# A change to a kernel

A Trainium2 kernel in Tile for eight cores. Each change is traced through the code before it is run; then its result is given, and at the end why.

## The inputs

From the reference program:

~~~python
D_MODEL = 1024
BATCH = 1
SEQ = 1024
DEPTH = 1
CONV_DIM = D_MODEL
CONV_KERNEL = 31
POOL_DIM = D_MODEL
POOL_WINDOWS = (2, 4, 8, 16)
N_POOL_GROUPS = len(POOL_WINDOWS)
POOL_GROUP_DIM = POOL_DIM // N_POOL_GROUPS
POOL_OUT_GROUP_DIM = D_MODEL // N_POOL_GROUPS
D_FF = 2816
FFN_KERNEL = 3
IN_COLS = 2 * CONV_DIM + POOL_DIM + 2 * D_MODEL
EPS = 1e-6
kernel_name = "hybrid_gated_conformer_pool_block"
_drawn_inputs = setup_float32
def setup_float32(seed: int = 0) -> dict:
    key = jax.random.key(0)
    ks = jax.random.split(key, 20)
    f32 = jnp.float32
    nrm = lambda k, shape: jax.random.normal(k, shape, f32)
    L, D = DEPTH, D_MODEL
    return {
        "x": nrm(ks[0], (BATCH, SEQ, D)),
        "w_in": nrm(ks[1], (L, D, IN_COLS)) * D ** -0.5,
        "b_in": nrm(ks[2], (L, IN_COLS)) * 0.02,
        "conv_dw_w": nrm(ks[3], (L, CONV_KERNEL, CONV_DIM)) * CONV_KERNEL ** -0.5,
        "conv_dw_b": nrm(ks[4], (L, CONV_DIM)) * 0.02,
        "conv_ln_g": 1.0 + 0.05 * nrm(ks[5], (L, CONV_DIM)),
        "conv_ln_b": 0.02 * nrm(ks[6], (L, CONV_DIM)),
        "conv_w_out": nrm(ks[7], (L, CONV_DIM, D)) * CONV_DIM ** -0.5,
        "pool_w": nrm(ks[8], (L, N_POOL_GROUPS, POOL_GROUP_DIM, POOL_OUT_GROUP_DIM)) * POOL_GROUP_DIM ** -0.5,
        "pool_scale": 1.0 + 0.05 * nrm(ks[9], (L, D)),
        "mix_w_out": nrm(ks[10], (L, D, D)) * D ** -0.5,
        "norm_mix": 1.0 + 0.05 * nrm(ks[11], (L, D)),
        "ffn_w_up": nrm(ks[12], (L, D, 2 * D_FF)) * D ** -0.5,
        "ffn_dw_w": nrm(ks[13], (L, FFN_KERNEL, 2 * D_FF)) * FFN_KERNEL ** -0.5,
        "ffn_dw_b": nrm(ks[14], (L, 2 * D_FF)) * 0.02,
        "ffn_w_down": nrm(ks[15], (L, D_FF, D)) * D_FF ** -0.5,
        "norm_ffn": 1.0 + 0.05 * nrm(ks[16], (L, D)),
        "norm_final": 1.0 + 0.05 * nrm(ks[17], (D,)),
    }
def setup_float32(seed=0):
    import zlib
    import numpy as np
    out = dict(_drawn_inputs(seed))
    spreads = {}
    factors = {'b_in': 6.445,
     'conv_dw_b': 4.413,
     'conv_ln_g': 2.858,
     'conv_ln_b': 8.0,
     'ffn_dw_b': 4.066,
     'pool_scale': 3.492,
     'norm_ffn': 2.711}
    for name, (base, spread) in spreads.items():
        noise = np.random.default_rng([zlib.crc32(name.encode()), seed]).standard_normal(out[name].shape)
        drawn = base * np.exp(spread * noise) if base else spread * noise
        out[name] = __import__('jax').numpy.asarray(drawn.astype(out[name].dtype))
    for name, factor in factors.items():
        out[name] = (out[name] * factor).astype(out[name].dtype)
    return out
def setup_inputs():
    return {k: jnp.asarray(v).astype(jnp.bfloat16) for k, v in setup_float32(0).items()}
~~~

## The kernel

This version passes the check below.

~~~python
import concourse.bass as bass
from concourse import mybir
from concourse.libnrt import CoreAddress, get_dma_mask_from_physical, logical_to_physical_core_id
BF = mybir.dt.bfloat16
F32 = mybir.dt.float32
ACT = mybir.ActivationFunctionType
ALU = mybir.AluOpType
ENG = mybir.EngineType
GROUPS = [list(range(8))]
EPS = 1e-6
T = 1024
D = 1024
KW = 31
NS = 34
FM = 256
FX = 384
F0X = 2048
XS = 640
F = 2816
KG = [(0,), (1,), (2, 3), (4, 5), (6, 7)]
XG = [[(0, 4), (1, 5), (2, 6, 3, 7)], [(0, 4, 1, 5), (2, 6, 3, 7)]]
XI = [{k: (g, ks.index(k)) for g, ks in enumerate(gs) for k in ks} for gs in XG]
XK = [0, 4, 1, 5, 2, 6, 3, 7]
KI = {k: (g, ks.index(k)) for g, ks in enumerate(KG) for k in ks}
MESH = ("core_a", "core_b", "hbm")
def input_shard_spec():
    return {
        "conv_dw_w": (None, None, MESH),
        "conv_dw_b": (None, MESH),
    }
def kernel(tc, ins, outs):
    with (
        tc.sbuf_pool(name="sb", bufs=1) as sb,
        tc.sbuf_pool(name="wk", bufs=2) as wk,
        tc.manual_schedule(),
    ):
        with tc.psum_pool(name="pacc", bufs=1) as pacc, tc.psum_pool(name="ps", bufs=5) as psp:
            _body(tc, tc.nc, ins, outs[0], sb, wk, psp, pacc)
def _body(tc, nc, ins, out, sb, wk, psp, pacc):
    def bank(shape, name, dt=F32):
        return psp.tile(shape, dt, tag="ps", name=name)
    epsx = sb.tile([128, 2], F32, name="epsx")
    nc.vector.memset(epsx[:, 0:1], D * EPS)
    nc.vector.memset(epsx[:, 1:2], EPS)
    dum = sb.tile([128, 8], F32, name="dum")
    def preload(func, col, src=None):
        src = epsx[:, 0:1] if src is None else src
        p = src.shape[0]
        nc.scalar.activation(dum[0:p, col:col + 1], src, func, scale=0.0, bias=epsx[0:p, 0:1])
    xo = sb.tile([128, D], BF, name="xo")
    w_in = ins["w_in"][0].rearrange("(k p) n -> p k n", p=128)
    w_own = [sb.tile([128, 8, 128], BF, name=f"wown{j}") for j in range(3)]
    va1 = sb.tile([6, 128], BF, name="va1")
    b3 = ins["b_in"][0, 0:3072].rearrange("(j r p) -> j r p", r=8, p=128)
    b2 = ins["b_in"][0, 3072:5120].rearrange("(r j p) -> r j p", r=8, p=128)
    for arm in tc.SwitchCoreId([ENG.SP], n=128):
        rank = arm.logical % 8
        nc.sync.dma_start(out=xo[:], in_=ins["x"][0, 128 * rank:128 * rank + 128, :])
        for j in (1, 0):
            c = 128 * rank + 1024 * j
            nc.sync.dma_start(out=w_own[j][:], in_=w_in[:, :, c:c + 128])
        nc.sync.dma_start(out=va1[0:3, :], in_=b3[:, rank, :])
        nc.sync.dma_start(out=va1[3:5, :], in_=b2[rank, :, :])
        nc.sync.dma_start(out=va1[5:6, :], in_=ins["conv_dw_b"][:])
    va0 = sb.tile([8, 128], BF, name="va0")
    nc.scalar.dma_start(out=va0[:], in_=ins["norm_mix"][0].rearrange("(k p) -> k p", p=128))
    cw = sb.tile([KW, 128], BF, name="cw")
    nc.scalar.dma_start(out=cw[:], in_=ins["conv_dw_w"][0])
    preload(ACT.Sqrt, 0)
    wz = sb.tile([128, 512], BF, name="wz")
    nc.vector.memset(wz[:], 0.0)
    def keep_warm(n, name):
        pw = bank([128, 512], name)
        for _ in range(n):
            nc.tensor.matmul(pw[:], lhsT=wz[:, 0:128], rhs=wz[:], start=True, stop=True)
    keep_warm(7, "ps_k0")
    pid_s = nc.sync.partition_id()
    par_s = pid_s % 2
    def load_w(j):
        nc.sync.dma_start(out=w_own[j][:], in_=w_in[:, :, bass.ds(pid_s * 128 + j * 1024, 128)])
    ident = sb.tile([128, 128], BF, name="ident")
    nc.gpsimd.memset(ident[:], 0.0)
    nc.gpsimd.affine_select(
        out=ident[:], in_=ident[:], compare_op=ALU.not_equal, fill=1.0, base=0,
        pattern=[[-1, 128]], channel_multiplier=1,
    )
    ident32 = sb.tile([128, 128], BF, name="ident32")
    nc.vector.tensor_scalar_mul(ident32[:], ident[:], 32.0)
    identp = sb.tile([128, 128], BF, name="identp")
    nc.vector.tensor_scalar_mul(
        identp[:].rearrange("p (s q m) -> p s q m", s=2, q=4),
        ident[:].rearrange("p (s m q) -> p s q m", s=2, q=4), 32.0,
    )
    hT = [sb.tile([128, 8, len(ks), 128], BF, name=f"hT{g}", tag=f"hT{g}") for g, ks in enumerate(KG)]
    u4 = sb.tile([128, 4, 264], BF, name="u4")
    nc.gpsimd.memset(u4[:, :, 0:8], 0.0)
    snd_p = sb.tile([128, 8, 2, 80], BF, name="snd_p")
    snd_u = sb.tile([128, 8, 128], BF, name="snd_u")
    snd_g = sb.tile([128, 8, 2, 128], BF, name="snd_g", tag="go1")
    rcv_p = sb.tile([128, 8, 2, 80], BF, name="rcv_p")
    rcv_u = sb.tile([128, 8, 128], BF, name="rcv_u")
    rcv_g = sb.tile([128, 8, 2, 128], BF, name="rcv_g", tag="pa1")
    nc.gpsimd.memset(snd_p[:, 0, 0, 0:16], 0.0)
    et = sb.tile([128, 4, NS, 32], BF, name="et", tag="et")
    va_t = sb.tile([128, 8], F32, name="va_t")
    va_b = sb.tile([128, 6], F32, name="va_b")
    va_q = sb.tile([128, 4, 2], F32, name="va_q")
    va_r = sb.tile([6, 4, 4, 32], BF, name="va_r")
    def to_columns(dst, src, n):
        pt = bank([128, 64], "ps_t", BF)
        nc.tensor.transpose(pt[:, 0:n], src[0:n, :], ident[0:n, 0:n])
        nc.vector.tensor_copy(dst[:, 0:n], pt[:, 0:n])
    def norm_send(cc, src, ssum, rest, gcol, hs, dst, sems, nm, after=lambda: None):
        sr = sb.tile([128, 2], F32, name=f"sr{nm}")
        nc.scalar.activation(sr[:, 0:1], ssum, ACT.Sqrt, bias=rest)
        nc.vector.reciprocal(sr[:, 1:2], sr[:, 0:1])
        dt = sb.tile([128, 128], BF, name=f"diag{nm}")
        nc.vector.tensor_scalar_mul(dt[:], identp[:], sr[:, 1:2])
        after()
        pss = []
        for ks in KG:
            ps = bank([128, 2, 128], "ps_x")
            for i, k in enumerate(ks):
                nc.tensor.matmul(
                    ps[:, i, :], lhsT=src[:, 128 * k:128 * k + 128], rhs=dt[:], start=True, stop=True
                )
            pss.append(ps)
        for g, ks in enumerate(KG):
            for i, k in enumerate(ks):
                if g % 2 == 0:
                    nc.vector.tensor_scalar_mul(hs[g][:, i, :], pss[g][:, i, :], gcol(k))
                else:
                    nc.scalar.activation(hs[g][:, i, :], pss[g][:, i, :], ACT.Copy, scale=gcol(k))
            cc.remote_dma_broadcast_einops(
                dst[g][:], hs[g][:], remote_sem=sems[g], repeat="R p k t -> S p R k t"
            )
        for g in range(len(KG)):
            cc.wait_inc(sems[g], 16, acquire=[dst[g][:]])
    def rhs_h(k, h):
        return hT[KI[k][0]][:, 4 * h:4 * h + 4, KI[k][1], :]
    def proj(lhs, h, name, mid=None, at=0):
        ps = bank([128, 512], name)
        for k in range(8):
            if k == at and mid:
                mid()
            nc.tensor.matmul(ps[:], lhsT=lhs(k), rhs=rhs_h(k, h), start=(k == 0), stop=(k == 7))
        return ps
    def rhs_q(k, q):
        t = hT[KI[k][0]][:, :, KI[k][1], :]
        return t.rearrange("p r (s q m) -> p r s q m", s=2, q=4)[:, :, :, q, :]
    def by_phase(ps):
        return ps[:].rearrange("p (s q m) -> p s q m", s=8, q=4)
    def in_order(dst):
        return dst.rearrange("p s (m q) -> p s q m", q=4)
    def uout(g, pg, pv):
        sg = wk.tile([128, 256], BF, name="sg", tag="sg")
        nc.scalar.activation(sg[:], pg, ACT.Sigmoid, bias=va_q[:, g, 1:2])
        nc.vector.scalar_tensor_tensor(
            out=u4[:, g, 8:264], in0=pv, scalar=va_q[:, g, 0:1], in1=sg[:], op0=ALU.add, op1=ALU.mult,
        )
    cwr = sb.tile([KW, 4, 4, 32], BF, name="cwr")
    rev = sb.tile([KW, 39], BF, name="rev")
    nc.gpsimd.memset(rev[:], 0.0)
    nc.gpsimd.affine_select(
        out=rev[:], in_=rev[:], compare_op=ALU.not_equal, fill=1.0, base=-33,
        pattern=[[1, 39]], channel_multiplier=1,
    )
    mk = sb.tile([128, 32], BF, name="mk")
    nc.gpsimd.tensor_tensor(mk[:], ident[:, 0:32], ident[:, 32:64], ALU.add)
    nc.gpsimd.tensor_tensor(mk[:], mk[:], ident[:, 64:96], ALU.add)
    nc.gpsimd.tensor_tensor(mk[:], mk[:], ident[:, 96:128], ALU.add)
    def build_taps():
        ps = bank([128, 5, 41], "ps_w")
        nc.tensor.matmul(ps[:, 4, 0:6], lhsT=va1[:], rhs=ident[0:6, 0:6], start=True, stop=True)
        for g in range(4):
            nc.tensor.matmul(
                ps[:, g, 0:39], lhsT=cwr[:, g, :, :].rearrange("k q c -> k (q c)"), rhs=rev[:],
                start=True, stop=True,
            )
            nc.tensor.matmul(
                ps[:, g, 39:41], lhsT=va_r[:, g, :, :].rearrange("k q c -> k (q c)"), rhs=ident[0:6, 0:2],
                start=True, stop=True,
            )
        wt = sb.tile([128, 4, NS], F32, name="wt")
        for q in range(4):
            sl = slice(32 * q, 32 * q + 32)
            nc.vector.tensor_copy(wt[sl, :, :], ps[sl, 0:4, 3 - q:3 - q + NS])
        nc.vector.tensor_copy(va_q[:], ps[:, 0:4, 39:41])
        nc.vector.tensor_copy(va_b[:], ps[:, 4, 0:6])
        for g in range(4):
            (nc.gpsimd if g < 2 else nc.vector).tensor_tensor(
                et[:, g, :, :], mk[:].unsqueeze(1).to_broadcast([128, NS, 32]),
                wt[:, g, :].unsqueeze(2).to_broadcast([128, NS, 32]), ALU.mult,
            )
    def conv(p0, p1):
        ps = bank([128, p1 - p0, 256], "ps_c")
        for p in range(p0, p1):
            n = 9 - p // 2
            for j in range(n):
                for g in range(4):
                    nc.tensor.matmul(
                        ps[32 * g:32 * g + 32, p - p0, :], lhsT=et[:, g, 4 * j + p, :],
                        rhs=u4[:, g, 8 - j:264 - j], start=(j == 0 and p == p0), stop=(j == n - 1),
                        skip_group_check=True,
                    )
        for p in range(p0, p1):
            dst = snd_u[:].rearrange("c s (x m p) -> c p x s m", x=2, p=4)[:, p]
            src = ps[:, p - p0, :].rearrange("c (x s m) -> c x s m", x=2, s=8)
            if p % 2:
                nc.vector.tensor_scalar_add(dst, src, va_b[:, 5:6])
            else:
                nc.scalar.activation(dst, src, ACT.Identity, bias=va_b[:, 5:6])
    sums = []
    sumt = sb.tile([128, 3200], F32, name="sumt", tag="sumt")
    rcv_pf = rcv_p[:].rearrange("p r x t -> p (r x) t")
    def pool_sum(g):
        prev = sums[g - 1] if g else rcv_pf
        sh = 1 << g
        n = 16 - 4 * g
        lo = 2 * sh - 1
        o = (0, 1280, 2240, 2880)[g]
        cur = sumt[:, o:o + n * 80].rearrange("p (n t) -> p n t", n=n)
        off = 0 if g == 0 else 4
        for eng, a, b in ((nc.vector, 0, 8), (nc.gpsimd, 8, 16)) if g == 0 else ((nc.gpsimd, 0, n),):
            eng.tensor_tensor(
                cur[:, a:b, lo:80], prev[:, off + a:off + b, lo:80], prev[:, off + a:off + b, lo - sh:80 - sh], ALU.add
            )
        sums.append(cur)
    def pool_fix():
        for g in range(4):
            nc.gpsimd.tensor_tensor(
                sums[g][:, 0:3:2, 16:32], sums[g][:, 0:3:2, 16:32],
                cor[:, g, :].unsqueeze(1).to_broadcast([128, 2, 16]), ALU.mult
            )
    def pool_out(g):
        nc.vector.scalar_tensor_tensor(
            out=pooled[:, 2 * g:2 * g + 2, :].rearrange("p r (x t) -> p (r x) t", x=2),
            in0=sums[g][:, 0:4, 16:80], scalar=1.0 / (2 << g),
            in1=rcv_pf[:, 4 * g:4 * g + 4, 16:80], op0=ALU.mult, op1=ALU.subtract,
        )
    with tc.collective(
        replica_groups=GROUPS, shared_outs=[t[:] for t in hT] + [rcv_p[:], rcv_u[:], rcv_g[:]], sems=8
    ) as cc:
        ss = sb.tile([128, 4], F32, name="ss")
        junk = wk.tile([128, D], BF, name="junk", tag="junk")
        nc.scalar.activation(junk[:, 0:XS], xo[:, 0:XS], ACT.Square, accum_out=ss[:, 0:1])
        nc.vector.scalar_tensor_tensor(
            out=junk[:, XS:D], in0=xo[:, XS:D], scalar=1.0, in1=xo[:, XS:D], op0=ALU.mult, op1=ALU.mult,
            accum_out=ss[:, 1:2],
        )
        nc.vector.tensor_scalar_add(ss[:, 2:3], ss[:, 1:2], D * EPS)
        hs0 = [sb.tile([128, len(ks), 128], BF, name=f"hsa{g}", tag=f"hs{g}") for g, ks in enumerate(KG)]
        norm_send(cc, xo, ss[:, 0:1], ss[:, 2:3], lambda k: va_t[:, k:k + 1], hs0, hT, cc.sems[0:5], "a",
                  after=lambda: to_columns(va_t, va0, 8))
        preload(ACT.Sigmoid, 1, hs0[3][:, 1, 0:1])
        nc.vector.tensor_copy(
            cwr[:], cw[:].rearrange("k (g c) -> k g c", g=4).unsqueeze(2).to_broadcast([KW, 4, 4, 32])
        )
        nc.vector.tensor_copy(
            va_r[:], va1[:].rearrange("k (g c) -> k g c", g=4).unsqueeze(2).to_broadcast([6, 4, 4, 32])
        )
        identf = sb.tile([128, 128], F32, name="identf")
        nc.vector.tensor_copy(identf[:], ident[:])
        pairf = sb.tile([128, 128], F32, name="pairf")
        for i in range(2):
            nc.vector.tensor_tensor(pairf[:, 64 * i:64 * i + 64], identf[:, 0:64], identf[:, 64:128], ALU.add)
        quadf = sb.tile([128, 4, 32], F32, name="quadf")
        nc.vector.tensor_copy(quadf[:], mk[:].unsqueeze(1).to_broadcast([128, 4, 32]))
        onesm = sb.tile([128, 128], BF, name="onesm")
        nc.vector.memset(onesm[:], 1.0 / 1024.0)
        onesf = sb.tile([128, 128], F32, name="onesf")
        nc.vector.memset(onesf[:], 1.0)
        nhalf = sb.tile([128, 2], F32, name="nhalf")
        nc.vector.memset(nhalf[:], -0.5)
        corr = sb.tile([128, 8, 4, 16], F32, name="corr")
        io = sb.tile([128, 16], F32, name="io")
        nc.gpsimd.iota(io[:], pattern=[[1, 16]], base=1, channel_multiplier=0, allow_small_or_imprecise_dtypes=True)
        nc.vector.memset(corr[:], 1.0)
        for g in range(4):
            w = float(2 << g)
            nc.vector.tensor_scalar(corr[:, 0, g, :], io[:], w, 1.0 / w, op0=ALU.min, op1=ALU.mult)
        nc.vector.reciprocal(corr[:, 0, :, :], corr[:, 0, :, :])
        pid_v = nc.vector.partition_id()
        cor = sb.tile([128, 4, 16], F32, name="cor")
        nc.vector.tensor_copy(cor[:], corr[:, bass.ds(pid_v, 1), :, :].rearrange("p o g t -> p (o g) t"))
        hm4 = sb.tile([128, 4], F32, name="hm4")
        nc.vector.memset(hm4[:], 1.0)
        nc.vector.memset(hm4[:, 0:1], 0.0)
        hm = sb.tile([128, 2], F32, name="hm")
        nc.vector.tensor_copy(hm[:, 0:1], hm4[:, bass.ds(pid_v // 2, 1)])
        nc.vector.tensor_scalar(hm[:, 1:2], hm[:, 0:1], -1.0, 1.0, op0=ALU.mult, op1=ALU.add)
        keep_warm(3, "ps_k1")
        vb = sb.tile([24, 128], BF, name="vb")
        w_gab = sb.tile([128, 8, 256], BF, name="w_gab", tag="go0")
        w_p = sb.tile([128, 4, 2, 256], BF, name="w_p", tag="pa0")
        ps_b = sb.tile([128, D], BF, name="ps_b")
        w_u = sb.tile([128, 8, 2, FM], BF, name="w_u")
        vf = sb.tile([4, 2, FM + FX], BF, name="vf")
        gfr = sb.tile([128, 512], BF, name="gfr")
        xe = sb.tile([128, 512], BF, name="xe")
        xq = sb.tile([128, 2, 256], BF, name="xq")
        nc.gpsimd.tensor_copy(w_own[2][0:1, 0, 0:1], hT[1][0:1, 7, 0, 0:1])
        load_w(2)
        nc.sync.dma_start(out=w_gab[:], in_=w_in[:, :, bass.ds(pid_s * 256 + 3072, 256)])
        for i, n in enumerate(("conv_ln_g", "conv_ln_b", "norm_ffn")):
            nc.sync.dma_start(out=vb[8 * i:8 * i + 8, :], in_=ins[n][0].rearrange("(k p) -> k p", p=128))
        def load_full(t, name, parts, which):
            v = ins[name][0].rearrange("(k p) n -> p k n", p=128)
            n = 8 // parts
            for h in which:
                nc.sync.dma_start(out=t[:, n * h:n * h + n, :], in_=v[:, n * h:n * h + n, :])
        nc.sync.dma_start(out=w_p[:], in_=ins["pool_w"][0].rearrange("g (k p) n -> p g k n", p=128))
        nc.sync.dma_start(out=ps_b[:], in_=ins["pool_scale"][0:1, :].to_broadcast([128, D]))
        def load_gain():
            for e in range(2):
                nc.sync.dma_start(
                    out=gfr[64 * e:64 * e + 64, :],
                    in_=ins["norm_final"][512 * e:512 * e + 512].unsqueeze(0).to_broadcast([64, 512]),
                )
        def load_rows():
            for e in range(2):
                nc.sync.dma_start(
                    out=xe[64 * e:64 * e + 64, :],
                    in_=ins["x"][0, bass.ds(pid_s * 64, 64), 512 * e:512 * e + 512],
                )
            for c in range(4):
                nc.sync.dma_start(
                    out=xq[32 * c:32 * c + 32, :, :],
                    in_=ins["x"][0, bass.ds(pid_s * 64 + 512, 64), 256 * c:256 * c + 256].rearrange(
                        "(t b) n -> t b n", b=2
                    ),
                )
        w_o = sb.tile([128, 8, D], BF, name="w_o", tag="w_o")
        load_full(w_o, "conv_w_out", 4, range(4))
        w_m = sb.tile([128, 8, D], BF, name="w_m", tag="w_m")
        up_v = ins["ffn_w_up"][0].rearrange("(k p) n -> p k n", p=128)
        def load_up(part):
            k, j = 4 * (part // 2), part % 2
            nc.sync.dma_start(out=w_u[:, k:k + 4, j, :], in_=up_v[:, k:k + 4, bass.ds(pid_s * FM + F * j, FM)])
        def load_taps():
            for j in range(2):
                for c0, cols in ((0, bass.ds(pid_s * FM + F * j, FM)), (FM, bass.ds(par_s * FX + F0X + F * j, FX))):
                    n = FX if c0 else FM
                    nc.sync.dma_start(out=vf[0:3, j, c0:c0 + n], in_=ins["ffn_dw_w"][0, :, cols])
                    nc.sync.dma_start(out=vf[3:4, j, c0:c0 + n], in_=ins["ffn_dw_b"][:, cols])
        def load_ffn():
            for j in range(2):
                nc.sync.dma_start(out=w_x[:, :, j, :], in_=up_v[:, :, bass.ds(par_s * FX + F0X + F * j, FX)])
        pgv = [[bank([128, 2, 256], "ps_gv") for b in range(2)] for j in range(2)]
        for k in range(8):
            for j in (1, 0):
                for g in range(4):
                    for q in range(4):
                        nc.tensor.matmul(
                            pgv[j][g // 2][32 * q:32 * q + 32, g % 2, :], lhsT=w_own[j][:, k, 32 * g:32 * g + 32],
                            rhs=rhs_q(k, q), start=(k == 0 and g % 2 == 0), stop=(k == 7), skip_group_check=True,
                        )
            if k == 2:
                build_taps()
        for g in range(4):
            uout(g, pgv[1][g // 2][:, g % 2, :], pgv[0][g // 2][:, g % 2, :])
        def pool_in(h):
            pp = proj(lambda k: w_own[2][:, k, :], h, "ps_p")
            nc.scalar.activation(
                in_order(snd_p[:, :, h, 16:80]), by_phase(pp), ACT.Identity, bias=va_b[:, 2:3]
            )
        pool_in(0)
        vb_t = sb.tile([128, 24], F32, name="vb_t")
        to_columns(vb_t, vb, 24)
        vb_c = sb.tile([128, 24], BF, name="vb_c")
        nc.vector.tensor_copy(vb_c[:], vb_t[:])
        lnw = sb.tile([128, 2, 8, 128], BF, name="lnw")
        nc.gpsimd.tensor_copy(
            lnw[:].rearrange("p a k t -> p (a k) t"), vb_c[:, 0:16].unsqueeze(2).to_broadcast([128, 16, 128])
        )
        nc.vector.tensor_tensor(
            w_p[:], w_p[:],
            ps_b[:].rearrange("p (g n) -> p g n", g=4).unsqueeze(2).to_broadcast([128, 4, 2, 256]), ALU.mult,
        )
        conv(0, 2)
        conv(2, 3)
        conv(3, 4)
        nc.vector.memset(w_m[0:1, 0, 0:1], 0.0)
        load_full(w_m, "mix_w_out", 4, range(1))
        cc.remote_dma_broadcast_einops(
            rcv_u[:], snd_u[:], remote_sem=cc.sems[6], rearrange="R p S f -> S p R f"
        )
        cc.wait_inc(cc.sems[6], 16, acquire=[rcv_u[:]])
        pool_in(1)
        sq = sb.tile([128, 8, 128], BF, name="sq", tag="sq")
        nc.vector.tensor_tensor(sq[:], rcv_u[:], rcv_u[:], ALU.mult)
        nc.vector.tensor_copy(w_m[0:1, 2, 0:1], sq[0:1, 7, 127:128])
        load_full(w_m, "mix_w_out", 4, range(1, 4))
        load_rows()
        load_up(0)
        load_up(1)
        nc.vector.tensor_copy(snd_p[:, 1:8, :, 0:16], snd_p[:, 0:7, :, 64:80])
        nc.vector.tensor_copy(snd_p[:, 0, 1, 0:16], snd_p[:, 7, 0, 64:80])
        cc.remote_dma_broadcast_einops(
            rcv_p[:].rearrange("p r x t -> p r (x t)"), snd_p[:].rearrange("p s x t -> p s (x t)"),
            remote_sem=cc.sems[5], rearrange="R p S f -> S p R f",
        )
        cc.wait_inc(cc.sems[5], 16, acquire=[rcv_p[:]])
        def gab(j, h, mid=None, at=6):
            ps = proj(lambda k: w_gab[:, k, 128 * j:128 * j + 128], h, "ps_g", mid, at)
            nc.scalar.activation(
                in_order(snd_g[:, :, j, 64 * h:64 * h + 64]), by_phase(ps),
                ACT.Sigmoid, bias=va_b[:, 3 + j:4 + j],
            )
        pmean = bank([128, 128], "ps_s")
        pst = bank([128, 2], "ps_s")
        def means():
            for k in range(8):
                nc.tensor.matmul(pmean[:], lhsT=onesm[:], rhs=rcv_u[:, k, :], start=(k == 0), stop=(k == 7))
            for k in range(8):
                nc.tensor.matmul(
                    pst[:, 0:1], lhsT=rcv_u[:, k, :], rhs=onesm[:, 0:1], start=(k == 0), stop=(k == 7)
                )
        gab(0, 0, means, 2)
        cen = sb.tile([128, 8, 128], BF, name="cen")
        nc.vector.tensor_tensor(
            cen[:], rcv_u[:], pmean[:].unsqueeze(1).to_broadcast([128, 8, 128]), ALU.subtract
        )
        nc.vector.tensor_tensor(cen[:], cen[:], lnw[:, 0, :, :], ALU.mult)
        def square_sums():
            for k in range(8):
                nc.tensor.matmul(pst[:, 1:2], lhsT=sq[:, k, :], rhs=onesm[:, 0:1], start=(k == 0), stop=(k == 7))
        gab(0, 1, square_sums, 0)
        st = sb.tile([128, 6], F32, name="st")
        nc.vector.tensor_copy(st[:, 0:2], pst[:])
        nc.vector.tensor_tensor(st[:, 2:3], st[:, 0:1], st[:, 0:1], ALU.mult)
        nc.vector.tensor_tensor(st[:, 3:4], st[:, 1:2], st[:, 2:3], ALU.subtract)
        nc.vector.tensor_scalar(st[:, 3:4], st[:, 3:4], 0.0, EPS, op0=ALU.max, op1=ALU.add)
        nc.gpsimd.tensor_tensor(st[:, 4:5], st[:, 3:4], nhalf[:, 0:1], ALU.pow)
        for g in range(4):
            pool_sum(g)
        pool_fix()
        dln = sb.tile([128, 128], F32, name="dln")
        nc.vector.tensor_scalar_mul(dln[:], identf[:], st[:, 4:5])
        lnr = []
        def ln_row():
            lnr.append(bank([128, 128], "ps_l"))
            nc.tensor.matmul(lnr[0][:], lhsT=onesf[:], rhs=dln[:], start=True, stop=True)
        gab(1, 0, ln_row)
        pln = lnr[0]
        z = sb.tile([128, 8, 128], BF, name="z")
        sz = sb.tile([128, 8, 128], BF, name="sz", tag="sz")
        def silu_in(h):
            c = slice(4 * h, 4 * h + 4)
            nc.vector.tensor_tensor(
                z[:, c, :], cen[:, c, :], pln[:].unsqueeze(1).to_broadcast([128, 4, 128]), ALU.mult
            )
            nc.vector.tensor_tensor(z[:, c, :], z[:, c, :], lnw[:, 1, c, :], ALU.add)
            nc.scalar.activation(sz[:, c, :], z[:, c, :], ACT.Sigmoid)
        silu_in(0)
        silu_in(1)
        gab(1, 1)
        cc.remote_dma_broadcast_einops(
            rcv_g[:], snd_g[:], remote_sem=cc.sems[7], rearrange="R p S j f -> S p R j f"
        )
        cc.wait_inc(cc.sems[7], 16, acquire=[rcv_g[:]])
    for h in range(2):
        c = slice(4 * h, 4 * h + 4)
        nc.vector.tensor_tensor(z[:, c, :], z[:, c, :], sz[:, c, :], ALU.mult)
    pooled = sb.tile([128, 8, 128], BF, name="pooled")
    for g in range(4):
        pool_out(g)
    w_x = sb.tile([128, 8, 2, FX], BF, name="w_x", tag="sumt")
    nc.scalar.copy(w_u[0:1, 4, 0, 0:1], snd_g[0:1, 7, 1, 127:128])
    preload(ACT.Sqrt, 2, sz[:, 7, 0:1])
    load_taps()
    for part in range(2, 4):
        load_up(part)
    load_ffn()
    load_gain()
    pm = [pacc.tile([128, 512], F32, name=f"ps_m{i}") for i in range(3)]
    def acc(xh, b):
        return pm[2][:, 256 * xh:256 * xh + 256] if b else pm[xh][:, 0:256]
    def add_x(xh):
        for b in range(2):
            nc.tensor.matmul(
                acc(xh, b), lhsT=ident[:], rhs=xq[:, b, :] if xh else xe[:, 256 * b:256 * b + 256],
                start=(xh == 0), stop=False,
                skip_group_check=True,
            )
    def halves(xh, b, lhs, rhs, first=False):
        n = 32 if xh else 64
        for e in range(128 // n):
            c = 256 * e if xh else 512 * e + 256 * b
            nc.tensor.matmul(
                acc(xh, b)[n * e:n * e + n, :], lhsT=lhs[:, b:64:2] if xh else lhs, rhs=rhs(c, c + 256),
                start=first, stop=False, skip_group_check=True,
            )
    gv = rcv_g[:].rearrange("p r j t -> p (r j) t")
    mg = sb.tile([128, 8, 128], BF, name="mg")
    pa = [bank([128, 4, 128], "ps_a") for _ in range(2)]
    def conv_out(q, kh):
        for oo in range(4):
            o = 4 * q + oo
            for k in range(4 * kh, 4 * kh + 4):
                nc.tensor.matmul(
                    pa[q][:, oo, :], lhsT=w_o[:, k, 128 * o:128 * o + 128], rhs=z[:, k, :],
                    start=(k == 0 and oo == 0), stop=(k == 7), skip_group_check=True,
                )
    def gate_a(q):
        t1 = wk.tile([128, 4, 128], BF, name="t1", tag="t1")
        nc.vector.tensor_tensor(t1[:], pa[q][:], gv[:, 4 * q:4 * q + 4, :], ALU.mult)
        return t1
    def pool_mm(q):
        pb = bank([128, 4, 128], "ps_b")
        for oo in range(4):
            o = 4 * q + oo
            g = o // 2
            for k in range(2):
                nc.tensor.matmul(
                    pb[:, oo, :], lhsT=w_p[:, g, k, 128 * (o % 2):128 * (o % 2) + 128],
                    rhs=pooled[:, 2 * g + k, :], start=(k == 0), stop=(k == 1),
                )
        t2 = wk.tile([128, 4, 128], BF, name="t2", tag="t2")
        nc.vector.tensor_tensor(t2[:], pb[:], gv[:, 8 + 4 * q:12 + 4 * q, :], ALU.mult)
        return t2
    conv_out(0, 0)
    conv_out(1, 0)
    conv_out(0, 1)
    t1a = gate_a(0)
    t2a = pool_mm(0)
    nc.vector.tensor_tensor(mg[:, 0:4, :], t1a[:], t2a[:], ALU.add)
    t2b = pool_mm(1)
    conv_out(1, 1)
    t1b = gate_a(1)
    nc.vector.tensor_tensor(mg[:, 4:8, :], t1b[:], t2b[:], ALU.add)
    def mix(xh, b, ks):
        for k in ks:
            halves(
                xh, b, mg[:, k, 64 * xh:64 * xh + 64], lambda c0, c1: w_m[:, k, c0:c1], xh == 1 and b == 0 and k == 0
            )
    x1b = sb.tile([128, 2, 512], BF, name="x1b")
    s2 = sb.tile([128, 4], F32, name="s2")
    hg = [[sb.tile([128, 8, len(ks), 64], BF, name=f"hg{xh}{g}") for g, ks in enumerate(gs)] for xh, gs in enumerate(XG)]
    hs1 = [[sb.tile([128, len(ks), 64], BF, name=f"hsb{xh}{g}") for g, ks in enumerate(gs)] for xh, gs in enumerate(XG)]
    gcol = vb_t[:, 16:24].rearrange("p (e c) -> p c e", e=2)
    rr = sb.tile([128, 2, 2, 64], F32, name="rr")
    gt = sb.tile([128, 512], F32, name="gt")
    gt_h = (
        gt[:].rearrange("p (c e t) -> p c e t", c=4, e=2),
        gt[:].rearrange("p (c e t) -> p c e t", c=4, e=4),
    )
    gcol_h = (gcol, vb_t[:, 16:24].rearrange("p (e c) -> p c e", c=2))
    turned = {}
    def row_sums(xh, b, s):
        junk = wk.tile([128, 256], BF, name="junk2", tag="junk")
        nc.scalar.activation(junk[:], acc(xh, b), ACT.Square, accum_out=s[:, 2 * xh + b:2 * xh + b + 1])
    def keep_rows(xh, b):
        row_sums(xh, b, s2)
        nc.vector.tensor_copy(x1b[:, xh, 256 * b:256 * b + 256], acc(xh, b))
    def row_root(xh):
        pn = pm[xh][:, 256:320]
        for b in range(2):
            nc.tensor.matmul(
                pn[:, 32 * b:32 * b + 32] if xh else pn,
                lhsT=s2[:, 2 * xh + b:2 * xh + b + 1].to_broadcast([128, 128]),
                rhs=quadf[:, 0, :] if xh else pairf[:, 0:64],
                start=False, stop=(b == 1), skip_group_check=True,
            )
        nc.scalar.activation(rr[:, xh, 0, :], pn, ACT.Sqrt, bias=epsx[:, 1:2], scale=1.0 / D)
    def inv_root(xh):
        nc.vector.reciprocal(rr[:, xh, 1, :], rr[:, xh, 0, :])
    def turn(xh, b):
        if b == 0:
            turned[xh] = bank([128, 4, 128], "ps_x")
        for c in range(2 * b, 2 * b + 2):
            nc.tensor.matmul(
                turned[xh][:, c, :], lhsT=x1b[:, xh, 128 * c:128 * c + 128], rhs=ident[:], start=True, stop=True
            )
    def gain(xh, b):
        e = 4 if xh else 2
        gc = gcol_h[xh] if xh else gcol[:, 2 * b:2 * b + 2, :]
        nc.vector.tensor_tensor(
            gt_h[xh][:, 2 * b:2 * b + 2, :, :],
            turned[xh][:, 2 * b:2 * b + 2, :].rearrange("p c (e t) -> p c e t", e=e),
            gc.unsqueeze(3).to_broadcast([128, 2, e, 128 // e]), ALU.mult,
        )
    def send_h(cc, xh, g, s0):
        ks = XG[xh][g]
        n = len(ks)
        if xh:
            for b in range(2):
                nc.vector.tensor_tensor(
                    hs1[1][g][:].rearrange("p (c h) (t b) -> p c h b t", c=2, b=2)[:, :, :, b, :],
                    gt_h[1][:, 2 * b:2 * b + 2, g:4:2, :],
                    rr[:, 1, 1, 32 * b:32 * b + 32].unsqueeze(1).unsqueeze(1).to_broadcast([128, 2, 2, 32]), ALU.mult,
                )
        else:
            nc.vector.tensor_tensor(
                hs1[0][g][:], gt_h[0][:, ks[0]:ks[0] + n // 2, :, :].rearrange("p c e t -> p (c e) t"),
                rr[:, 0, 1, :].unsqueeze(1).to_broadcast([128, n, 64]), ALU.mult,
            )
        cc.remote_dma_broadcast_einops(
            hg[xh][g][:], hs1[xh][g][:], remote_sem=cc.sems[s0 + g], repeat="R p k t -> S p R k t"
        )
    add_x(0)
    mix(0, 0, range(4))
    mix(0, 1, range(4))
    mix(0, 0, range(4, 8))
    keep_rows(0, 0)
    mix(0, 1, range(4, 8))
    keep_rows(0, 1)
    mix(1, 0, range(4))
    hq = sb.tile([128, 8, 2, 130], BF, name="hq", tag="et")
    def up_mm(ps, j, f, h, i):
        k = XK[i]
        if h is None:
            nc.tensor.matmul(
                ps[:, 0:260], lhsT=w_x[:, k, j, 128 * f:128 * f + 128], rhs=hq[:, i, :, :].rearrange("p s t -> p (s t)"),
                start=(i == 0), stop=(i == 7),
            )
        else:
            g, c = XI[h][k]
            nc.tensor.matmul(
                ps[:], lhsT=w_u[:, k, j, 128 * f:128 * f + 128], rhs=hg[h][g][:, :, c, :],
                start=(i == 0), stop=(i == 7),
            )
    half = lambda h: [(j, f, h) for f in range(2) for j in range(2)]
    first = half(0)
    with tc.collective(replica_groups=GROUPS, shared_outs=[t[:] for ts in hg for t in ts], sems=5) as cc:
        row_root(0)
        turn(0, 0)
        gain(0, 0)
        mix(1, 1, range(2))
        turn(0, 1)
        inv_root(0)
        send_h(cc, 0, 0, 0)
        send_h(cc, 0, 1, 0)
        gain(0, 1)
        send_h(cc, 0, 2, 0)
        mix(1, 0, range(4, 8))
        add_x(1)
        keep_rows(1, 0)
        mix(1, 1, range(2, 8))
        keep_rows(1, 1)
        pt = bank([128, 10, 4], "ps_t", BF)
        vf_t = sb.tile([128, 10, 4], F32, name="vf_t")
        for f in range(5):
            for j in range(2):
                nc.tensor.transpose(pt[:, 2 * f + j, :], vf[:, j, 128 * f:128 * f + 128], ident[0:4, 0:4])
        nc.vector.tensor_copy(vf_t[:], pt[:])
        turn(1, 0)
        gain(1, 0)
        for g in range(3):
            cc.wait_inc(cc.sems[g], 16, acquire=[hg[0][g][:]])
        pss = {g: bank([128, 512], "ps_u") for g in first}
        for g in first[:2]:
            up_mm(pss[g], *g, 0)
        row_root(1)
        turn(1, 1)
        for g in first[2:]:
            up_mm(pss[g], *g, 0)
        gain(1, 1)
        inv_root(1)
        send_h(cc, 1, 0, 3)
        send_h(cc, 1, 1, 3)
        for g in range(3, 5):
            cc.wait_inc(cc.sems[g], 16, acquire=[hg[1][g - 3][:]])
    preload(ACT.Gelu_apprx_tanh, 3, rr[:, 1, 0, 0:1])
    wd_v = ins["ffn_w_down"][0, 0:F0X, :].rearrange("(r f p) n -> f p r n", f=2, p=128)
    w_d0 = [sb.tile([128, len(ks), D], BF, name=f"wd0{g}", tag=f"hT{g}") for g, ks in enumerate(KG)]
    w_d1 = sb.tile([128, 8, D], BF, name="wd1", tag="w_m")
    w_dx = sb.tile([128, 6, D], BF, name="wdx")
    nc.vector.tensor_copy(w_d0[0][0:1, 0, 0:1], hg[1][1][0:1, 7, 3, 0:1])
    for g, ks in enumerate(KG):
        nc.sync.dma_start(out=w_d0[g][:], in_=wd_v[0, :, ks[0]:ks[-1] + 1, :])
    for r in range(0, 8, 4):
        nc.sync.dma_start(out=w_d1[:, r:r + 4, :], in_=wd_v[1, :, r:r + 4, :])
    def load_wdx():
        nc.vector.tensor_copy(w_dx[0:1, 0, 0:1], act[1][0:1, 0, 7, 0:1])
        for i, off in enumerate((par_s * FX + F0X, par_s * (-FX) + (F0X + FX))):
            nc.sync.dma_start(
                out=w_dx[:, 3 * i:3 * i + 3, :],
                in_=ins["ffn_w_down"][0, bass.ds(off, FX), :].rearrange("(x p) n -> p x n", p=128),
            )
    def wd(f, r, a, b):
        if f == 0:
            return w_d0[KI[r][0]][:, KI[r][1], a:b]
        return w_d1[:, r, a:b] if f == 1 else w_dx[:, r, a:b]
    def gather_pair():
        prev, own = bass.ds((pid_v // 2 * 2 + 7) % 8, 1), bass.ds(pid_v // 2 * 2, 2)
        o = 0
        for xh in range(2):
            for g, ks in enumerate(XG[xh]):
                k = slice(o % 8, o % 8 + len(ks))
                o += len(ks)
                t = hg[xh][g]
                nc.vector.tensor_copy(
                    hq[:, k, xh, 2:130].rearrange("p k (r t) -> p r k t", r=2), t[:, own, :, :]
                )
                last = t[:, prev, :, 62:64].rearrange("p o k t -> p (o k) t")
                if xh == 0:
                    nc.vector.tensor_scalar_mul(hq[:, k, 0, 0:2], last, hm[:, 0:1])
                    nc.vector.tensor_scalar_mul(hq[:, k, 1, 0:2], t[:, 7, :, 62:64], hm[:, 1:2])
                else:
                    nc.vector.scalar_tensor_tensor(
                        out=hq[:, k, 1, 0:2], in0=last, scalar=hm[:, 0:1], in1=hq[:, k, 1, 0:2],
                        op0=ALU.mult, op1=ALU.add,
                    )
    act = [sb.tile([128, 2, 8, 64], BF, name=f"act{f}", tag=("sq", "sz")[f]) for f in range(2)]
    acts = [sb.tile([128, 2, 8, 64], BF, name=f"acts{f}", tag=("go0", "go1")[f]) for f in range(2)]
    actx = sb.tile([128, 2, 3, 2, 64], BF, name="actx", tag="u_ph")
    actl = sb.tile([128, 3, 2, 64], BF, name="actl", tag="pa1")
    actp = sb.tile([128, 3, 2, 64], BF, name="actp")
    ubt = sb.tile([128, 4 * (2 + T) + 6 * 260], BF, name="ubt", tag="w_o")
    def ub(j, f, h):
        if h is None:
            c = 4 * (2 + T) + (3 * j + f) * 260
            return ubt[:, c:c + 260]
        c = (2 * j + f) * (2 + T)
        return ubt[:, c:c + 2 + T]
    for j in range(2):
        for f in range(2):
            nc.gpsimd.memset(ub(j, f, 0)[:, 0:2], 0.0)
    def conv3(ps, j, f, h):
        row = 2 * (f + (2 if h is None else 0)) + j
        col = lambda q: vf_t[:, row, q:q + 1]
        b = ub(j, f, h)
        yt = wk.tile([128, 512], F32, name="y", tag="y", bufs=3)
        yb = wk.tile([128, 512], BF, name="yb", tag="yb", bufs=4)
        if h is None:
            y, yo = (t[:, 0:256].rearrange("p (s t) -> p s t", s=2) for t in (yt, yb))
            b = b.rearrange("p (s t) -> p s t", s=2)
            nc.scalar.copy(ub(j, f, h), ps[:, 0:260])
            src = ps[:, 0:260].rearrange("p (s t) -> p s t", s=2)[:, :, 2:130]
            taps = [b[:, :, q:q + 128] for q in range(2)]
        else:
            t0 = 512 * h
            y, yo, src = yt[:], yb[:], ps[:]
            nc.scalar.copy(b[:, t0 + 2:t0 + 514], ps[:])
            taps = [b[:, t0 + q:t0 + q + 512] for q in range(2)]
        nc.scalar.activation(y, src, ACT.Identity, scale=col(2), bias=col(3))
        nc.vector.scalar_tensor_tensor(out=y, in0=taps[1], scalar=col(1), in1=y, op0=ALU.mult, op1=ALU.add)
        nc.vector.scalar_tensor_tensor(out=yo, in0=taps[0], scalar=col(0), in1=y, op0=ALU.mult, op1=ALU.add)
        done[j, f, h] = yb
    order = first + [(j, f, None) for f in range(3) for j in range(2)] + half(1)
    done = {}
    for i in range(1, 4):
        for g in first:
            up_mm(pss[g], *g, i)
    for g in first:
        for i in range(4, 8):
            up_mm(pss[g], *g, i)
    gather_pair()
    def gelu_gate(f, h):
        n = 256 if h is None else 512
        ge = wk.tile([128, 512], BF, name="ge", tag="ge")
        nc.scalar.activation(ge[:, 0:n], done[0, f, h][:, 0:n], ACT.Gelu_apprx_tanh)
        if h is None:
            nc.vector.tensor_tensor(
                actx[:, :, f, :, :].rearrange("p d s t -> p s d t"),
                ge[:, 0:n].rearrange("p (s d t) -> p s d t", s=2, d=2),
                done[1, f, h][:, 0:n].rearrange("p (s d t) -> p s d t", s=2, d=2), ALU.mult,
            )
            return
        eng = nc.gpsimd if h == 0 else nc.vector
        eng.tensor_tensor(act[f][:, h, :, :].rearrange("p s t -> p (s t)"), ge[:], done[1, f, h][:], ALU.mult)
        cc.remote_dma_broadcast_einops(
            acts[f][:, h, :, :], act[f][:, h, :, :], remote_sem=cc.sems[2 * h + f], rearrange="R p S f -> S p R f"
        )
    def own_act(cc):
        nc.vector.tensor_copy(
            actl[:], actx[:, bass.ds(pid_v % 2, 1), :, :, :].rearrange("p o f s t -> p (o f) s t")
        )
        for f in range(2):
            cc.wait_inc(cc.sems[f], 16, acquire=[acts[f][:, 0, :, :]])
        for arm in tc.SwitchCoreId([ENG.Pool], n=128):
            rank, node = arm.logical % 8, arm.node_id_4
            peer = logical_to_physical_core_id(arm.logical - rank + (rank ^ 1), node)
            to = CoreAddress.from_physical(peer)
            cc.remote_dma(
                actp[:], actx[:, (rank ^ 1) % 2, :, :, :], remote_sem=cc.sems[4], pid=to.pnc, routing_id=to.rid,
                dma_engine_mask=get_dma_mask_from_physical(arm.pa.phys, peer),
            )
            cc.wait_inc(
                cc.sems[4], get_dma_mask_from_physical(peer, arm.pa.phys).bit_count(), acquire=[actp[:]]
            )
    s3 = sb.tile([128, 10], F32, name="s3")
    g32 = sb.tile([128, 512], BF, name="g32", tag="z")
    nc.gpsimd.tensor_scalar_mul(g32[:], gfr[:], 32.0)
    g32q = sb.tile([128, 256], BF, name="g32q")
    for c in range(4):
        p, n = slice(32 * c, 32 * c + 32), 256 * (c % 2)
        nc.gpsimd.tensor_copy(g32q[p, :], g32[p, n:n + 256])
    with tc.collective(
        replica_groups=GROUPS, shared_outs=[t[:] for t in acts] + [actp[:]], sems=5
    ) as cc:
        late = None
        for g in order:
            if g not in pss:
                pss[g] = bank([128, 512], "ps_u")
                for i in range(8):
                    up_mm(pss[g], *g, i)
            conv3(pss[g], *g)
            if late:
                gelu_gate(*late)
                if late == (1, 0):
                    load_wdx()
                if late == (2, None):
                    own_act(cc)
                late = None
            if g[0] == 1:
                late = g[1:]
        gelu_gate(*late)
        for f in range(2):
            cc.wait_inc(cc.sems[2 + f], 16, acquire=[acts[f][:, 1, :, :]])
    blocks = [(f, r) for f in range(3) for r in range(8 if f < 2 else 6)]
    def down(xh, b, which):
        for f, r in which:
            if f < 2:
                lhs = acts[f][:, xh, r, :]
            else:
                lhs = (actl if r < 3 else actp)[:, r % 3, xh, :]
            halves(xh, b, lhs, lambda c0, c1: wd(f, r, c0, c1))
    fin_a = sb.tile([128, 4, D], BF, name="fin_a", tag="w_o")
    fin_b = sb.tile([128, 2, 2, D], BF, name="fin_b", tag="w_u")
    x2g = sb.tile([128, 2, 512], F32, name="x2g", tag="pa0")
    yo = sb.tile([128, 2, 512], BF, name="yo", tag="x1b")
    rows_a = out[0, 0:512, :].rearrange("(i p) n -> p i n", p=128)
    rows_b = out[0, 512:1024, :].rearrange("(q b) n -> b q n", b=2)
    with tc.collective(replica_groups=GROUPS, shared_outs=[fin_a[:], fin_b[:]], sems=6) as cc:
        preload(ACT.Sqrt, 4, act[1][:, 1, 7, 0:1])
        cc.wait_entry_barrier(synchronizes=[fin_a[:], fin_b[:]])
        def send_out(i, own, pieces, store):
            for arm in tc.SwitchCoreId([ENG.Pool, ENG.SP] + [ENG.Activation] * (i == 2), n=128):
                rank, node = arm.logical % 8, arm.node_id_4
                first = logical_to_physical_core_id(arm.logical - rank, node)
                to = CoreAddress.from_physical(first)
                if rank or i == 1:
                    for dst, src in pieces(rank):
                        cc.remote_dma(
                            dst, src, remote_sem=cc.sems[2 * i + rank // 4], pid=to.pnc, routing_id=to.rid,
                            dma_engine_mask=get_dma_mask_from_physical(arm.pa.phys, first),
                        )
                if rank:
                    continue
                if i != 1:
                    own()
                for h, (r0, r1) in enumerate(((0 if i == 1 else 1, 4), (4, 8))):
                    arrivals = sum(
                        get_dma_mask_from_physical(
                            logical_to_physical_core_id(arm.logical + r, node), first
                        ).bit_count() for r in range(r0, r1)
                    )
                    store(h, lambda part: cc.wait_inc(
                        cc.sems[2 * i + h], arrivals * (4 if i else 2), acquire=[part]
                    ))
        def norm_a():
            rs = s3[:, 7:8]
            nc.scalar.activation(yo[:, 0, 0:256], x2g[:, 0, 0:256], ACT.Copy, scale=rs)
            nc.vector.tensor_scalar_mul(yo[:, 0, 256:512], x2g[:, 0, 256:512], rs)
            def own():
                for e in range(2):
                    nc.sync.dma_start(
                        out=rows_a[0:64, 0, 512 * e:512 * e + 512], in_=yo[64 * e:64 * e + 64, 0, :]
                    )
            def pieces(rank):
                p = 64 * (rank % 2)
                return [
                    (fin_a[p:p + 64, rank // 2, 512 * e:512 * e + 512], yo[64 * e:64 * e + 64, 0, :])
                    for e in range(2)
                ]
            def store(h, wait):
                wait(fin_a[:, 2 * h:2 * h + 2, :])
                if h == 0:
                    nc.sync.dma_start(out=rows_a[64:128, 0, :], in_=fin_a[64:128, 0, :])
                    nc.sync.dma_start(out=rows_a[:, 1, :], in_=fin_a[:, 1, :])
                else:
                    nc.sync.dma_start(out=rows_a[:, 2:4, :], in_=fin_a[:, 2:4, :])
            send_out(0, own, pieces, store)
        def norm_b(b):
            rs = s3[:, 8 + b:9 + b]
            y = yo[:, 1, 256 * b:256 * b + 256]
            x2 = x2g[:, 1, 256 * b:256 * b + 256]
            nc.scalar.activation(y[:, 0:128], x2[:, 0:128], ACT.Copy, scale=rs)
            nc.vector.tensor_scalar_mul(y[:, 128:256], x2[:, 128:256], rs)
            def own():
                for c in range(4):
                    nc.scalar.dma_start(out=rows_b[1, 0:32, 256 * c:256 * c + 256], in_=y[32 * c:32 * c + 32, :])
            def store(h, wait):
                r0 = 32 if b == 1 and h == 0 else 0
                part = fin_b[r0:128, b, h, :]
                wait(part)
                nc.sync.dma_start(out=rows_b[b, 128 * h + r0:128 * h + 128, :], in_=part)
            def pieces(rank):
                p = 32 * (rank % 4)
                return [
                    (fin_b[p:p + 32, b, rank // 4, 256 * c:256 * c + 256], y[32 * c:32 * c + 32, :])
                    for c in range(4)
                ]
            send_out(1 + b, own, pieces, store)
        def sums_out(xh, b):
            c = slice(256 * b, 256 * b + 256)
            row_sums(xh, b, s3)
            nc.vector.tensor_tensor(x2g[:, xh, c], acc(xh, b), g32q[:] if xh else g32[:, c], ALU.mult)
        def root_out(xh, b):
            i = xh + b
            pn = pm[xh][:, 320 + b:321 + b]
            for j in (b,) if xh else range(2):
                nc.tensor.matmul(
                    pn, lhsT=quadf[:].rearrange("p a c -> p (a c)") if xh else pairf[:],
                    rhs=s3[:, 2 * xh + j:2 * xh + j + 1], start=False, stop=True, skip_group_check=True,
                )
            nc.scalar.activation(s3[:, 4 + i:5 + i], pn, ACT.Sqrt, bias=epsx[:, 0:1])
            nc.vector.reciprocal(s3[:, 7 + i:8 + i], s3[:, 4 + i:5 + i])
        for b in range(2):
            down(0, b, blocks)
            sums_out(0, b)
        down(1, 0, blocks[:6])
        root_out(0, 0)
        norm_a()
        down(1, 0, blocks[6:])
        sums_out(1, 0)
        down(1, 1, blocks[:9])
        root_out(1, 0)
        norm_b(0)
        down(1, 1, blocks[9:])
        sums_out(1, 1)
        root_out(1, 1)
        norm_b(1)
~~~

## The check

Each version is built for the chip and then run in the instruction-level simulator with its race detector on. The run must end, and the outputs must be finite and agree with the reference within bounds. A version can fail by a data race, a semaphore race, a deadlock, NaN or inf, wrong values, a read of memory that it has not written, or a refusal by the build. The simulator fills memory that was never written with NaN and refuses most reads of bytes that still belong to an earlier tile. Tile gives a tile its slot at its first write; tiles of one tag take their slots in the order in which the code first writes them, while other ready work may be reordered; a deadlock over slots is found when the kernel is built.

## Change 1, to the kernel above

~~~diff
--- before.py
+++ after.py
@@ -15,7 +15,7 @@
 FM = 256
 FX = 384
 F0X = 2048
-XS = 640
+XS = 736
 F = 2816
 KG = [(0,), (1,), (2, 3), (4, 5), (6, 7)]
 XG = [[(0, 4), (1, 5), (2, 6, 3, 7)], [(0, 4, 1, 5), (2, 6, 3, 7)]]
@@ -55,7 +55,8 @@
     b2 = ins["b_in"][0, 3072:5120].rearrange("(r j p) -> r j p", r=8, p=128)
     for arm in tc.SwitchCoreId([ENG.SP], n=128):
         rank = arm.logical % 8
-        nc.sync.dma_start(out=xo[:], in_=ins["x"][0, 128 * rank:128 * rank + 128, :])
+        for c in (0, 512):
+            nc.sync.dma_start(out=xo[:, c:c + 512], in_=ins["x"][0, 128 * rank:128 * rank + 128, c:c + 512])
         for j in (1, 0):
             c = 128 * rank + 1024 * j
             nc.sync.dma_start(out=w_own[j][:], in_=w_in[:, :, c:c + 128])
@@ -243,14 +244,17 @@
     ) as cc:
         ss = sb.tile([128, 4], F32, name="ss")
         junk = wk.tile([128, D], BF, name="junk", tag="junk")
-        nc.scalar.activation(junk[:, 0:XS], xo[:, 0:XS], ACT.Square, accum_out=ss[:, 0:1])
+        for i, (a, b) in enumerate(((0, 512), (512, XS))):
+            nc.scalar.activation(junk[:, a:b], xo[:, a:b], ACT.Square, accum_out=ss[:, i:i + 1])
         nc.vector.scalar_tensor_tensor(
             out=junk[:, XS:D], in0=xo[:, XS:D], scalar=1.0, in1=xo[:, XS:D], op0=ALU.mult, op1=ALU.mult,
-            accum_out=ss[:, 1:2],
-        )
-        nc.vector.tensor_scalar_add(ss[:, 2:3], ss[:, 1:2], D * EPS)
+            accum_out=ss[:, 2:3],
+        )
+        nc.vector.scalar_tensor_tensor(
+            out=ss[:, 3:4], in0=ss[:, 2:3], scalar=D * EPS, in1=ss[:, 0:1], op0=ALU.add, op1=ALU.add
+        )
         hs0 = [sb.tile([128, len(ks), 128], BF, name=f"hsa{g}", tag=f"hs{g}") for g, ks in enumerate(KG)]
-        norm_send(cc, xo, ss[:, 0:1], ss[:, 2:3], lambda k: va_t[:, k:k + 1], hs0, hT, cc.sems[0:5], "a",
+        norm_send(cc, xo, ss[:, 1:2], ss[:, 3:4], lambda k: va_t[:, k:k + 1], hs0, hT, cc.sems[0:5], "a",
                   after=lambda: to_columns(va_t, va0, 8))
         preload(ACT.Sigmoid, 1, hs0[3][:, 1, 0:1])
         nc.vector.tensor_copy(
@@ -517,7 +521,7 @@
                     rhs=pooled[:, 2 * g + k, :], start=(k == 0), stop=(k == 1),
                 )
         t2 = wk.tile([128, 4, 128], BF, name="t2", tag="t2")
-        nc.vector.tensor_tensor(t2[:], pb[:], gv[:, 8 + 4 * q:12 + 4 * q, :], ALU.mult)
+        (nc.gpsimd if q else nc.vector).tensor_tensor(t2[:], pb[:], gv[:, 8 + 4 * q:12 + 4 * q, :], ALU.mult)
         return t2
     conv_out(0, 0)
     conv_out(1, 0)
@@ -626,7 +630,7 @@
         row_root(0)
         turn(0, 0)
         gain(0, 0)
-        mix(1, 1, range(2))
+        mix(1, 1, range(4))
         turn(0, 1)
         inv_root(0)
         send_h(cc, 0, 0, 0)
@@ -636,7 +640,7 @@
         mix(1, 0, range(4, 8))
         add_x(1)
         keep_rows(1, 0)
-        mix(1, 1, range(2, 8))
+        mix(1, 1, range(4, 8))
         keep_rows(1, 1)
         pt = bank([128, 10, 4], "ps_t", BF)
         vf_t = sb.tile([128, 10, 4], F32, name="vf_t")
@@ -827,7 +831,7 @@
         preload(ACT.Sqrt, 4, act[1][:, 1, 7, 0:1])
         cc.wait_entry_barrier(synchronizes=[fin_a[:], fin_b[:]])
         def send_out(i, own, pieces, store):
-            for arm in tc.SwitchCoreId([ENG.Pool, ENG.SP] + [ENG.Activation] * (i == 2), n=128):
+            for arm in tc.SwitchCoreId([ENG.Pool, ENG.SP], n=128):
                 rank, node = arm.logical % 8, arm.node_id_4
                 first = logical_to_physical_core_id(arm.logical - rank, node)
                 to = CoreAddress.from_physical(first)
@@ -881,7 +885,7 @@
             nc.vector.tensor_scalar_mul(y[:, 128:256], x2[:, 128:256], rs)
             def own():
                 for c in range(4):
-                    nc.scalar.dma_start(out=rows_b[1, 0:32, 256 * c:256 * c + 256], in_=y[32 * c:32 * c + 32, :])
+                    nc.sync.dma_start(out=rows_b[1, 0:32, 256 * c:256 * c + 256], in_=y[32 * c:32 * c + 32, :])
             def store(h, wait):
                 r0 = 32 if b == 1 and h == 0 else 0
                 part = fin_b[r0:128, b, h, :]
@@ -901,11 +905,13 @@
         def root_out(xh, b):
             i = xh + b
             pn = pm[xh][:, 320 + b:321 + b]
-            for j in (b,) if xh else range(2):
-                nc.tensor.matmul(
-                    pn, lhsT=quadf[:].rearrange("p a c -> p (a c)") if xh else pairf[:],
-                    rhs=s3[:, 2 * xh + j:2 * xh + j + 1], start=False, stop=True, skip_group_check=True,
-                )
+            j = 2 * xh + b
+            if xh == 0:
+                nc.vector.tensor_tensor(s3[:, 0:1], s3[:, 0:1], s3[:, 1:2], ALU.add)
+            nc.tensor.matmul(
+                pn, lhsT=quadf[:].rearrange("p a c -> p (a c)") if xh else pairf[:], rhs=s3[:, j:j + 1],
+                start=False, stop=True, skip_group_check=True,
+            )
             nc.scalar.activation(s3[:, 4 + i:5 + i], pn, ACT.Sqrt, bias=epsx[:, 0:1])
             nc.vector.reciprocal(s3[:, 7 + i:8 + i], s3[:, 4 + i:5 + i])
         for b in range(2):
~~~

### Trace

**Step 1. Hunks in diff order.**
- `XS = 736` moves the split of the row's square sum between ScalarE and VectorE.
- The load of `xo` becomes two DMAs of 512 columns.
- The square sum becomes two `ACT.Square` pieces (columns 0 and 1 of `ss`) plus the VectorE piece (column 2). A new `scalar_tensor_tensor` fills `ss[:, 3:4]`.
- `norm_send` now gets `ss[:, 1:2]` and `ss[:, 3:4]`.
- The product with `pb` in `pool_mm` goes to GpSimd for `q` = 1. It touches a `ps` bank, `gv` and `t2`.
- `mix(1, 1, ...)` is split as 0..3 and 4..7 instead of 0..1 and 2..7. It touches the bank `pm[2]`.
- `send_out` drops Activation from the core switch, and `own` of `norm_b` issues from SP.
- `root_out` adds two columns of `s3` on VectorE and issues one matmul.

**Step 2. The two loads of `xo`.** Trips: c = 0 writes `xo[:, 0:512]`, and c = 512 writes `xo[:, 512:1024]`. Together they cover all 1024 columns of the tile, with source rows `128 * rank` to `128 * rank + 128` as before. The inner `c` is rebound in the following `for j in (1, 0)` loop before its use there, so no stale value leaks. Both DMAs run on SP, which the arm lists. The readers (the Square pieces, the VectorE piece and the matmuls of `norm_send`) depend on these writes through the tile's access history. Every byte is written before a read.

**Step 3. Does the square sum count every column once?** Piece i = 0 is (0, 512), accumulated into `ss[:, 0:1]`. Piece i = 1 is (512, 736), into `ss[:, 1:2]`. VectorE takes 736..1024 into `ss[:, 2:3]`. That is 512 + 224 + 288 = 1024 columns, disjoint.

The new instruction computes (`ss[:, 2:3]` + `D * EPS`) + `ss[:, 0:1]` into `ss[:, 3:4]`. `norm_send` then applies Sqrt to `ssum` = `ss[:, 1:2]` with bias `rest` = `ss[:, 3:4]`. The argument is the sum over all columns plus `D * EPS`, counted once. `ss` has four columns, so index 3 exists. The two SBUF inputs of the new VectorE instruction both start at partition 0, so the quadrant rule is met. Column 0 comes from ScalarE and is read on VectorE; Tile orders that edge. The values agree with the old formula.

**Step 4. The `pool_mm` hunk.** The new line is `(nc.gpsimd if q else nc.vector).tensor_tensor(t2[:], pb[:], gv[:, 8 + 4 * q:12 + 4 * q, :], ALU.mult)`.

Trip q = 0: the engine is `nc.vector`, and VectorE may read one PSUM tensor. Trip q = 1, from `t2b = pool_mm(1)`: the engine is `nc.gpsimd`, and `in0` is `pb[:]`.

Where does `pb` live? `pb = bank([128, 4, 128], "ps_b")`, and `bank` is `psp.tile(shape, dt, tag="ps", name=name)`, with `psp` opened by `tc.psum_pool(name="ps", bufs=5)`. It is also the output of `nc.tensor.matmul(pb[:, oo, :], ...)`. So it is a PSUM tile of 512 fp32 per partition, one bank.

Could the engine choice be rerouted? The call names `nc.gpsimd` explicitly, not `nc.any`, so there is no engine pick left to steer it away. Is an SBUF copy made first? No line between the matmuls and the product writes one. The Trainium skill's PSUM page states that GpSimd has no PSUM read or write port, and that any GpSimd op with a PSUM operand fails the back end's verifier.

The call is not conditional on data: `pool_mm(1)` is traced once, always. The operand is therefore illegal for its engine.

**Step 5. Other GpSimd instructions, for contrast.** `pool_sum` and `pool_fix` on GpSimd use `sumt`, `rcv_pf` and `cor`; `gelu_gate` for h = 0 uses `ge` and `done`, which are SBUF tiles from `wk`. `et`, `mk` and `lnw` are also SBUF. The line in step 4 is the only GpSimd operand in the changed code that is in PSUM.

**Step 6. Split of `mix(1, 1, ...)`.** The first call now runs k = 0..3, the second k = 4..7; each k appears once. `mg[:, 0:4]` and `mg[:, 4:8]` are both written before the second collective opens, so k = 2 and 3 are available early. `w_m` for k up to 3 is loaded before.

Does the accumulation survive? `acc(1, 1)` is `pm[2][:, 256:512]`. `add_x(0)` with b = 1 starts on `pm[2][:, 0:256]` with `start=True` over all partitions, clearing the bank's written bits. At k = 0 `first` is False for b = 1, so the columns 256..511 are overwritten where clear, and k = 1 adds. No later `start=True` touches `pm[2]`: `mix(1, 0, ...)` starts on `pm[1]`. `add_x(1)` adds `xq` with `start=False`, falling after k = 3 instead of after k = 1; addition order changes only rounding. Nothing is lost.

**Step 7. `send_out` and `own`.** For i = 2, rank 0 runs `own()`, now four `nc.sync.dma_start` calls, c = 0..3, writing `rows_b[1, 0:32, 256 * c ...]` from `y[32 * c:32 * c + 32, :]`. SP is in the arm's list. Does anything else in the arms use ScalarE? `store` uses `nc.sync`, and the remote pieces and waits go through `cc`. The activation that writes `y` precedes the switch. With the scalar DMAs gone, no Activation instruction remains inside, so dropping the engine is consistent. Store rows for b = 1, h = 0 begin at `r0` = 32, so the regions stay disjoint.

**Step 8. `root_out`.** For (0, 0): i = 0, `pn = pm[0][:, 320:321]`, j = 0. VectorE sets `s3[:, 0:1]` to the sum of columns 0 and 1, both written by `row_sums(0, 0, s3)` and `row_sums(0, 1, s3)`. One matmul with `pairf` then gives the same sum that two matmuls gave.

For (1, 0): j = 2, `pm[1][:, 320:321]`. For (1, 1): j = 3, `pm[1][:, 321:322]`. These equal the old `2 * xh + j` with j = b. `start=False` lands on columns no earlier matmul wrote since the bank's last `start=True` (`row_root` used 256..319), so the value is overwritten rather than added. The new add has both inputs at partition 0 and its output in place elementwise. This holds.

**Step 9. Weighing.** The arithmetic, accumulation and switch hunks keep their results. One fault remains, the GpSimd read of `pb` in `pool_mm(1)`. It is present on every schedule and is met while the kernel is built, before any simulation. The forecast is a refusal by the build over the PSUM operand on GpSimd.

Verdict before the run: the build refuses it (chance of passing: 2 in 100).

### Result

The version was refused by the build.

~~~text
ValueError: I-1872 (InstTensorTensor): ins[0], tensor 'ps_b_1862', is in PSUM, which the Pool engine (nc.gpsimd) cannot read or write, and the compiler refuses it. Issue this instruction on nc.vector or nc.scalar, or give it a tensor in SBUF
~~~

## Trying a fix

Step 4 already found this fault. The message's InstTensorTensor is the product of `pool_mm(1)`, its `ins[0]` is `pb[:]`, and the tensor `ps_b_1862` is the bank named "ps_b". The repair can give that product an engine that reaches PSUM; VectorE needs no extra copy or tile.

~~~diff
--- before.py
+++ after.py
@@ -522,5 +522,5 @@
                 )
         t2 = wk.tile([128, 4, 128], BF, name="t2", tag="t2")
-        (nc.gpsimd if q else nc.vector).tensor_tensor(t2[:], pb[:], gv[:, 8 + 4 * q:12 + 4 * q, :], ALU.mult)
+        nc.vector.tensor_tensor(t2[:], pb[:], gv[:, 8 + 4 * q:12 + 4 * q, :], ALU.mult)
         return t2
     conv_out(0, 0)
~~~

VectorE may read the one PSUM input `pb`, and `gv` and `t2` are in SBUF, so the refusal goes. No tile or semaphore is added. The refusal could have hidden a fault in the other hunks, but the square sum covers 1024 columns once, `mix(1, 1, ...)` covers each k once, the switch keeps only Pool and SP work, and the single matmul of `root_out` gets the same total. A pass is expected. Chance of passing: 94 in 100.

The patched version passed the check.

The patched version passes, which confirms that the PSUM operand on GpSimd was all that the build refused; the patched version was not run on a chip. The patch cures the fault and adds no ordering. It gives up one part of the change, the move of the second product off VectorE. The other hunks passed together, and no run tested any of them alone. The patch restores this one line as it was before the change. The message also allows a tensor in SBUF as the operand; no run tried that.

## Why change 1 failed

The deciding rule is that GpSimd can neither read nor write PSUM. It comes from the message and from the Trainium skill's PSUM page. Before the change both products of `pool_mm` were issued on `nc.vector`, which may take one tensor input from PSUM. The operand was in PSUM then too, so the engine alone made the instruction illegal.

On a chip. The build refuses this version, so no program exists and nothing reaches a chip.

The trace in hindsight. Step 4 decided it and holds: it followed the operand through `bank` to its pool, saw that the engine is named outright, and found no copy to SBUF in between. Step 9 placed the refusal in the build, as it happened.

The refusal settled nothing about the hunks of steps 2, 3, 6, 7 and 8. The patched version keeps them all, and its pass shows that together they hold as far as the check reaches.

To carry over. When a change moves an instruction to GpSimd, trace every operand, the output included, to the pool that allocated it, for each value that selects the engine; one PSUM operand makes the instruction illegal.
